# A change to a kernel

A Trainium2 kernel in raw Bass. Each change is traced through the code before it is run; then its result is given, and at the end why.

## The inputs

From the reference program:

~~~python
D_MODEL = 1024
BATCH = 1
SEQ = 256
DEPTH = 2
GRID_W = 64
CTX_LEN = 256
N_EVEN = (DEPTH + 1) // 2
N_ODD = DEPTH // 2
EPS = 1e-6
ROPE_HEAD_DIM = 64
ROPE_FREQS = ROPE_HEAD_DIM // 4
ROPE_BASE = 10000.0
SC_WIDTH = D_MODEL // 2
DA_HEADS = 4
DA_HEAD_DIM = ROPE_HEAD_DIM
DA_V_DIM = 2 * DA_HEAD_DIM
DA_QK_WIDTH = DA_HEADS * 2 * DA_HEAD_DIM
DA_WIDTH = DA_HEADS * DA_V_DIM
Q_BLOCK = 128
EVEN_SPLITS = (SC_WIDTH, 2 * SC_WIDTH, 3 * SC_WIDTH, 3 * SC_WIDTH + DA_QK_WIDTH, 3 * SC_WIDTH + 2 * DA_QK_WIDTH)
EVEN_IN = 3 * SC_WIDTH + 2 * DA_QK_WIDTH + DA_WIDTH
EVEN_OUT = SC_WIDTH + DA_WIDTH
POOL_WINDOWS = (2, 4, 8, 16)
POOL_RADII = tuple(w // 2 for w in POOL_WINDOWS)
POOL_GROUPS = 4
POOL_WIDTH = D_MODEL // 2
POOL_GROUP_DIM = POOL_WIDTH // POOL_GROUPS
RET_HEADS = 4
RET_QK_DIM = ROPE_HEAD_DIM
RET_V_DIM = 2 * RET_QK_DIM
RET_QK_WIDTH = RET_HEADS * RET_QK_DIM
RET_WIDTH = RET_HEADS * RET_V_DIM
RET_CHUNK = 128
ODD_OUT = POOL_WIDTH + RET_WIDTH
CHUNK = 64
def setup_inputs(seed=0):
    out = dict(first_inputs(seed))
    for name, value in second_inputs(seed + 1).items():
        if name != "x":
            out[name + "_2"] = value
    return out
def setup_inputs(seed=0):
    import zlib
    import numpy as np
    out = dict(_drawn_inputs(seed))
    spreads = {}
    factors = {'da_q_norm': 8.0,
     'da_k_norm': 8.0,
     'da_lq1': 8.0,
     'da_lk1': 8.0,
     'da_lq2': 8.0,
     'da_lk2': 8.0,
     'da_subln_g': 5.304,
     'pool_scale': 5.709,
     'ret_gn_g': 8.0,
     'ffn_conv_b': 8.0,
     'gdn_norm_w_2': 8.0,
     'hgrn_lb_logits_2': 8.0,
     'hgrn_norm_w_2': 8.0,
     'gla_w_gk2_2': 3.185,
     'gla_b_gk_2': 8.0,
     'gla_norm_w_2': 22.282}
    for name, (base, spread) in spreads.items():
        noise = np.random.default_rng([zlib.crc32(name.encode()), seed]).standard_normal(out[name].shape)
        drawn = base * np.exp(spread * noise) if base else spread * noise
        out[name] = __import__('jax').numpy.asarray(drawn.astype(out[name].dtype))
    for name, factor in factors.items():
        out[name] = (out[name] * factor).astype(out[name].dtype)
    return out
~~~

## The kernel

This version passes the check below. Parts that the changes do not touch are left out, as marked.

~~~python
from contextlib import ExitStack
import numpy as np
import concourse.bass as bass
from concourse import mybir
ACT = mybir.ActivationFunctionType
ALU = mybir.AluOpType
AXX = mybir.AxisListType.X
F32 = mybir.dt.float32
F32R = mybir.dt.float32r
I32 = mybir.dt.int32
D = 1024
KC = 8
# ... lines 13 to 24 left out
def token(key, sem, value, when=0.0):
    return (key, sem, value, when)
# ... lines 27 to 34 left out
    for _, count in instruction.ins.outs[0].ap[1:]:
        n *= count
    return n
class Engine:
    def __init__(self, engine, sem, fixed=0.0, rate=0.0):
        self.engine = engine
        self.sem = sem
        self.fixed, self.rate = fixed, rate
        self.count = 0
        self.clock = 0.0
        self.passed = {}
    def wait(self, *tokens):
        for tok in tokens:
# ... lines 48 to 52 left out
            key, sem, value, when = tok
            self.clock = max(self.clock, when)
            if self.passed.get(key, 0) < value:
                self.engine.wait_ge(sem, value)
# ... lines 57 to 60 left out
    def done(self, instruction, half=False):
        self.count += 1
        instruction.then_inc(self.sem, 1)
# ... lines 64 to 67 left out
    def last(self):
        return token(id(self), self.sem, self.count, self.clock + HOP)
class ScalarEngine(Engine):
    def activation(self, out, src, func, **kw):
# ... lines 72 to 77 left out
        return self.engine.activation(out, src, func, **kw)
    def __call__(self, *tokens):
        self.before = self.clock
# ... lines 81 to 83 left out
    def dma_start(self, dst, src):
        return self.engine.dma_start(dst, src)
class TensorEngine(Engine):
# ... lines 87 to 89 left out
    def matmul(self, out, lhs, rhs, **kw):
        instruction = self.engine.matmul(out, lhs, rhs, **kw)
        n, m = columns_out(instruction), 1
        for _, count in instruction.ins.ins[1].ap[1:]:
# ... lines 94 to 97 left out
    def transpose(self, out, src, ident):
        self.clock += 0.11
        return self.engine.transpose(out, src, ident)
class Slot:
    def __init__(self, t, free=()):
        self.t = t
        self.free = list(free)
        self.held = False
# ... lines 106 to 108 left out
class Pair:
    def __init__(self, hi, lo, at=None):
        self.hi, self.lo, self.at = hi, lo, at
class Ring:
    def __init__(self, slots):
        self.slots = list(slots)
# ... lines 115 to 118 left out
    def take(self):
        free = [s for s in self.slots if not s.held]
        assert free, "no slot is free"
        s = min(free, key=lambda s: ready_at(s.free))
        self.slots.remove(s)
        self.slots.append(s)
# ... lines 125 to 131 stand in the diff
        sem = lambda name: ctx.enter_context(nc.semaphore(name))
        self.sem = sem
        self.pe = TensorEngine(nc.tensor, sem("pe_done"))
        self.act = ScalarEngine(nc.scalar, sem("act_done"), 0.1, 0.00083)
        self.dve = Engine(nc.vector, sem("dve_done"), 0.07, 0.00105)
        self.pool = Engine(nc.gpsimd, sem("pool_done"), 0.15, 0.0021)
        self.dma_clock = 0.0
        self.sp = Engine(nc.sync, None)
        self.banks = [Slot(ctx.enter_context(nc.psum_tensor(f"bank{i}", [128, 512], F32))) for i in range(8)]
        self.plan = plan
        self.phase_tok = []
        self.raws, self.splits = [], []
# ... lines 144 to 150 stand in the diff
        self.side = None
        self.small_free = []
        self.sides = []
        self.pending_split = None
        self.enough = 99
    def sb(self, name, shape, dt=F32, ctx=None):
        self.named += 1
        return (ctx or self.ctx).enter_context(self.nc.sbuf_tensor(f"{name}_{self.named}", shape, dt))
# ... lines 159 to 163 left out
    def arrival(self, key, sem, value, size, *after):
        self.dma_clock = max([self.dma_clock] + [ready_at(t) for t in after]) + size / 350e3
        return token(key, sem, value, self.dma_clock + 2.0)
    def beside(self, *gens):
        for g in gens:
            self.sides.append([0.0, g])
# ... lines 170 to 184 left out
    def tick(self):
        self.prepare_units()
        self.step()
    def until(self, condition):
        while not condition():
            self.prepare_units()
# ... lines 191 to 201 left out
    def claim(self, ring, n=1):
        while not ring.ready(n):
            yield True
        slots = [ring.take() for _ in range(n)]
# ... lines 206 to 213 left out
    def add_split(self, hi, lo, free, units=None):
        slot = Slot((hi, lo), free)
        slot.limit = None if units is None else self.used + units
        self.splits.append(slot)
    def add_weight_buffers(self, nraw, nsplit, ctx, units=None):
        for _ in range(nraw):
            r = Slot(self.sb("raw", [128, 2048], ctx=ctx), self.phase_tok)
            r.sem = self.sem(f"raw_in{len(self.raws)}")
            r.loads = 0
            self.raws.append(r)
        for _ in range(nsplit):
            self.add_split(self.sb("whi", [128, 1024], F32R, ctx=ctx), self.sb("wlo", [128, 1024], F32R, ctx=ctx),
                           self.phase_tok, units)
    def load_blocks(self):
        while self.loaded < len(self.plan) and any(not r.held for r in self.raws):
            slot = [r for r in self.raws if not r.held][0]
            self.raws.remove(slot)
            self.raws.append(slot)
            slot.held = True
            kind, src = self.plan[self.loaded]
            dst = slot.t[:, :].rearrange("p (k c) -> p k c", k=BLOCK_ROWS[kind])
            self.sp(slot.free).dma_start(dst, src).then_inc(slot.sem, 16)
            slot.loads += 1
            arrived = self.arrival(("raw", id(slot)), slot.sem, 16 * slot.loads, 1 << 20, slot.free)
            self.block[self.loaded] = (slot, arrived)
            self.loaded += 1
    def split_slot(self):
        now = max(self.pe.clock, self.act.clock)
        last = lambda s: s.limit is not None and s.limit <= self.split_n + LAST
        self.splits = [s for s in self.splits if s.limit is None or s.held or self.split_n < s.limit]
        free = [s for s in self.splits if not s.held]
        return min(free, key=lambda s: (not last(s), max(now, ready_at(s.free)), s.limit is None)) if free else None
    def split_hi(self):
        u = self.split_n
        raw, arrived = self.block[u // 2]
        kind, j = self.plan[u // 2][0], u % 2
        out = self.split_slot()
        self.splits.remove(out)
        self.splits.append(out)
        out.held = True
        if kind == "cols":
            src = raw.t[:, :].rearrange("p (k c) -> p k c", k=8)[:, :, 128 * j:128 * j + 128]
            hi, lo = [a[:, :].rearrange("p (k c) -> p k c", k=8) for a in out.t]
        else:
            src = raw.t[:, 1024 * j:1024 * j + 1024]
            hi, lo = [a[:, :] for a in out.t]
        t_hi = self.act.done(self.act(arrived, out.free).activation(hi, src, ACT.Copy))
        self.split_n += 1
        self.pending_split = (u, out, raw, arrived, src, hi, lo, t_hi)
    def split_lo(self):
        u, out, raw, arrived, src, hi, lo, t_hi = self.pending_split
        self.pending_split = None
        e = self.dve if max(self.dve.clock, ready_at(t_hi)) + 1.15 < max(self.pool.clock, ready_at(t_hi)) + 2.3 + POOL_LATER else self.pool
        t_lo = e.done(e(arrived, out.free, t_hi).tensor_tensor(lo, src, hi.bitcast(F32), ALU.subtract))
        self.units[u] = (out, t_lo)
        if u % 2:
            raw.release(raw.read, t_lo)
            self.load_blocks()
        raw.read = t_lo
    def can_split(self):
        self.load_blocks()
        if self.pending_split or self.split_n >= 2 * len(self.plan) or self.split_n // 2 not in self.block:
# ... lines 276 to 278 left out
    def prepare_units(self, most=99):
        if len(self.units) >= self.enough:
            return
        end = self.split_n + most
        while self.split_n < end or self.pending_split:
            if self.pending_split and ready_at(self.pending_split[-1]) <= max(self.pe.clock, self.dve.clock, self.pool.clock):
                self.split_lo()
            elif self.split_n < end and self.can_split() and ready_at(self.block[self.split_n // 2][1]) <= max(self.pe.clock, self.act.clock):
                self.split_hi()
            else:
                break
    def unit(self):
        self.load_blocks()
        while self.used not in self.units:
            if self.pending_split:
                self.split_lo()
            else:
                self.split_hi()
        self.used += 1
        return self.units.pop(self.used - 1)
    def raw_block(self):
# ... lines 300 to 306 stand in the diff
    return [("cols", w[:, c:c + 256].rearrange("(k p) c -> p k c", p=128)) for c in range(c0, c0 + ncols, 256)]
def plan_rows(w, r0, nrows):
    return [("rows", w[r:r + 256, :].rearrange("(k p) c -> p k c", p=128)) for r in range(r0, r0 + nrows, 256)]
def plan_tokv(w, c0):
    return [("tokv", w[512 * i:512 * i + 512, c0:c0 + 512].rearrange("(k p) c -> p k c", p=128)) for i in range(2)]
# ... lines 312 to 317 left out
NPARAM = sum(n for _, n in PARAMS)
CONSTS = [("ident", 128), ("upper", 128), ("blk2", 2), ("ropec", 256), ("ropes", 256)]
NCONST = sum(n for _, n in CONSTS)
# ... lines 321 to 326 left out
def rsqrt_small(core, out, src, scale, eps, *after, arg=None):
    arg = out if arg is None else arg
    tok = core.dve.done(core.dve(*after).tensor_scalar(arg, src, scale, eps, ALU.mult, ALU.add))
# ... lines 330 to 332 left out
class Norm:
    def __init__(self, core, n, sums, bank, squares, acc):
        self.core, self.n, self.sums, self.bank = core, n, sums, bank
        self.nt = n // 128
        self.squares, self.acc = squares, acc
        self.k = 0
    def chunk(self, x, tok):
        core, n = self.core, self.n
        act, dve, acc = core.act, core.dve, self.acc
        if self.k == 0:
            self.q_tok = act.done(act(tok, acc.free).activation(acc.t[:, 0:n], x, ACT.Square))
            self.x0, self.s_tok = x, tok
        else:
            s = self.squares.take()
            t = act.done(act(tok, s.free).activation(s.t[:, 0:n], x, ACT.Square))
            if self.sums:
                first = self.x0 if self.k == 1 else acc.t[:, 256:512]
                self.s_tok = dve.done(dve(tok, self.s_tok, acc.free).tensor_tensor(acc.t[:, 256:512], first, x, ALU.add))
            adder = core.pool if self.k < KC - 2 else dve
            self.q_tok = adder.done(adder(t, self.q_tok).tensor_tensor(acc.t[:, 0:n], acc.t[:, 0:n], s.t[:, 0:n], ALU.add))
            s.release(self.q_tok)
        self.k += 1
    def sum_partitions(self):
        acc, core = self.acc, self.core
        e = core.pe(self.s_tok, self.bank.free)
        first = True
        if self.sums:
            for i in range(self.nt):
                e.matmul(self.bank.t[:, 8 + i:9 + i], acc.t[:, 256 + 128 * i:384 + 128 * i], core.ones[:, 0:1],
                         start=first, stop=True, skip_group_check=True)
                first = False
        core.pe(self.q_tok)
        for i in range(self.nt):
            ins = e.matmul(self.bank.t[:, i:i + 1], acc.t[:, 128 * i:128 * i + 128], core.ones[:, 0:1],
                           start=first, stop=True, skip_group_check=True)
            first = False
        self.done = core.pe.done(ins)
        acc.release(self.done)
    def spread(self, tok, col_ap, bank, c0, nt=None):
        pe = self.core.pe
        e = pe(tok, bank.free)
        for i in range(nt or self.nt):
            ins = e.matmul(bank.t[:, c0 + 128 * i:c0 + 128 * i + 128], col_ap[:, i:i + 1].to_broadcast([128, 128]),
                           self.core.ident, start=(i == 0), stop=True, skip_group_check=True)
        return pe.done(ins)
# ... lines 378 to 393 left out
def cols_group(core, outs, starts, xh, xl, chunk_tok, *after, n=512):
# ... lines 395 to 397 left out
    for k in range(KC):
        for i, (out, start, (slot, split)) in enumerate(zip(outs, starts, units)):
            e = core.pe(chunk_tok(k), split)
            hi, lo = [a[:, 128 * k:128 * k + 128] for a in slot.t]
            ins = triple(e, out, hi, lo, xh[:, k, 0:n], xl[:, k, 0:n], start and k == 0, k == KC - 1)
            if k == KC - 1:
                done.append(core.pe.done(ins))
# ... lines 405 to 411 left out
class Rows:
    def __init__(self, core, outs, starts, nk, tail=2):
        self.ntail = tail
        self.core, self.outs, self.starts, self.nk = core, outs, starts, nk
        self.k = 0
        self.tail = []
    def chunk(self, yh, yl, *after):
        core = self.core
        slot, split = core.unit()
        if self.k >= self.nk - self.ntail:
            self.tail.append((slot, split, yh, yl, list(after)))
            self.k += 1
            return None
        for f, out in enumerate(self.outs):
            e = core.pe(split, *after)
            hi, lo = [a[:, 128 * f:128 * f + 128] for a in slot.t]
            ins = triple(e, out, hi, lo, yh, yl, self.starts[f] and self.k == 0, False)
            if f < KC - 1:
                core.tick()
        done = core.pe.done(ins)
        slot.release(done)
        core.tick()
        self.k += 1
        return done
    def last(self, f):
        for slot, split, yh, yl, after in self.tail:
# ... lines 438 to 445 left out
def setup(core, params, consts):
    core.par_t = core.sb("params", [128, NPARAM])
    core.con_t = core.sb("consts", [128, NCONST])
    core.in_sem = core.sem("small_in")
    core.in_n = 0
    core.par = columns(core.par_t, PARAMS)
    core.con = columns(core.con_t, CONSTS)
    core.ident = core.con["ident"]
    core.upper = core.con["upper"]
    core.sp().dma_start(core.par_t[:, :], params).then_inc(core.in_sem, 16)
    core.sp().dma_start(core.con_t[:, :], consts).then_inc(core.in_sem, 16)
    core.small = core.arrival("small", core.in_sem, 32, 1 << 19)
    core.ones_t = core.sb("ones", [128, 128])
    core.ones = core.ones_t
    core.ones_tok = core.dve.done(core.dve().memset(core.ones_t[:, :], 1.0))
    core.small_t = core.sb("small", [128, 64])
    core.vectors = core.sb("vectors", [128, 8])
    core.vectors_free = None
    core.exponent = core.sb("exponent", [128, 16])
    core.exponent_tok = core.pool.done(core.pool().memset(core.exponent[:, :], -0.5))
def load_small(core, dst, src, name):
# ... lines 467 to 473 stand in the diff
    def into_columns(b, slot, tok):
        e = pe(tok, core.small, cols.free)
        for f in range(2):
            c = 4 * b + 2 * f
            ins = e.matmul(cols.t[:, c:c + 2], slot.t[0:2, 128 * f:128 * f + 128], core.ident[0:2, 0:2],
# ... lines 479 to 482 left out
    for b in range(8):
# ... lines 484 to 486 left out
        e = pe(arrived, sc_tok, bank.free)
        for k in range(KC):
            ins = e.matmul(bank.t[0:2, 0:256], sc[:, k, :], w[:, k, :], start=(k == 0), stop=(k == KC - 1))
        done = pe.done(ins)
        raw.release(done)
        core.load_blocks()
        slot = stage.take()
        tok = act.done(act(done, slot.free).activation(slot.t[0:2, 0:256], bank.t[0:2, 0:256], ACT.Copy))
        bank.release(tok)
# ... lines 496 to 501 stand in the diff
    tok = dve.done(dve(done, core.small).tensor_tensor(mod[0][:, :, 0:16], p, b, ALU.add))
    cols.release(tok)
    return tok
def modulation_buffers(core, ctx):
    return ([Slot(core.sb(f"modw{i}", [128, 512], ctx=ctx)) for i in range(3)],
            [Slot(core.sb(f"modacc{i}", [128, 512], ctx=ctx)) for i in range(2)])
def modulation_rest(core, w, acc, mod, mod_w, sc, sc_tok):
    dve, pe, sp = core.dve, core.pe, core.sp
    sems = [core.sem(f"modw_in{i}") for i in range(3)]
    steps = [(0, c0, 2) for c0 in range(2048, 6144, 512)]
    steps += [(1, c0, 2 if c0 < 2048 else 1) for c0 in range(0, 6144, 512)]
    loads = [(l, c0, k) for l, c0, _ in steps for k in range(KC)]
    arrived = {}
    def load(n):
        if n < len(loads):
            l, c0, k = loads[n]
            s = w[n % 3]
            sp(s.free).dma_start(s.t[:, :], mod_w[l, 128 * k:128 * k + 128, c0:c0 + 512]).then_inc(sems[n % 3], 16)
            arrived[n] = core.arrival(("modw", n % 3), sems[n % 3], 16 * (n // 3 + 1), 1 << 18, s.free)
# ... lines 521 to 523 left out
    for l, c0, nv in steps:
        tok = [acc[0].free, acc[1].free]
        for k in range(KC):
            yield arrived[n]
            for v in range(nv):
                e = dve(arrived[n], sc_tok, tok[v])
                if k == 0:
                    ins = e.tensor_scalar(acc[v].t[:, :], w[n % 3].t[:, :], sc[:, k, v:v + 1], None, ALU.mult)
                else:
                    ins = e.scalar_tensor_tensor(out=acc[v].t[:, :], in0=w[n % 3].t[:, :], scalar=sc[:, k, v:v + 1],
# ... lines 534 to 551 left out
        tok = dve.done(dve(done).tensor_tensor(
            mod[l][:, 0:nv, f0:f0 + 4], bank.t[:, 0:4 * nv].rearrange("p (v f) -> p v f", v=nv), b, ALU.add))
# ... lines 554 to 556 left out
class Attention:
    def __init__(self, core, ctx, yh, yl, tmp):
        self.core, self.yh, self.yl, self.tmp = core, yh, yl, tmp
        sb = lambda name, shape: core.sb(name, shape, ctx=ctx)
        slots = lambda name, n, shape: Ring([Slot(sb(f"{name}{i}", shape), core.phase_tok) for i in range(n)])
        self.q = slots("att_q", 2, [128, 512])
        self.kx = slots("att_k", 2, [128, 512])
        self.shuf = slots("att_shuf", 1, [128, 256])
        self.p = slots("att_p", 4, [128, 512])
        self.pt = slots("att_pt", 1, [128, 4, 256])
        self.ptc = slots("att_ptc", 1, [128, 2, 256])
        self.v = sb("att_v", [128, 4, 512])
        self.v_tok = []
        self.small = slots("att_small", 2, [128, 56])
        self.rope = sb("att_rope", [128, 4, 256])
        self.cols = sb("att_cols", [128, 8])
        self.heads = {}
    def prepare(self):
        core, dve, par, con = self.core, self.core.dve, self.core.par, self.core.con
# ... lines 576 to 592 left out
        core, act, dve, pool = self.core, self.core.act, self.core.dve, self.core.pool
# ... lines 594 to 616 left out
    def head(self, h):
        core, act, dve, pe, side = self.core, self.core.act, self.core.dve, self.core.pe, self.core.side
# ... lines 619 to 635 left out
        _, r_tok = rsqrt_small(core, s[:, 8:16], stat.t[:, 8:16], 1.0 / 64, 1e-6, done, sm.free)
# ... lines 637 to 639 left out
        src = s[:, 8:16].rearrange("p (t m) -> p t m", t=4).unsqueeze(3).to_broadcast([128, 4, 2, 64])
# ... lines 641 to 655 left out
        for job in ("lat0", "lat1", "ctx"):
# ... lines 657 to 696 left out
            else:
# ... lines 698 to 710 left out
                for m in range(2):
# ... lines 712 to 714 left out
                    sc = s[:, 4 + m:8 + m:2]
# ... lines 716 to 787 left out
class Conv:
    def __init__(self, core, ctx, yh, yl):
        self.core, self.yh, self.yl = core, yh, yl
        self.c = Ring([Slot(core.sb(f"conv_c{i}", [128, 512], ctx=ctx), core.phase_tok) for i in range(2)])
        self.pad = core.sb("conv_pad", [128, 2, 258], ctx=ctx)
        self.pad_free = core.pool.done(core.pool(core.phase_tok).memset(self.pad[:, :, :], 0.0))
        self.held = []
# ... lines 795 to 801 left out
        core, dve = self.core, self.core.dve
# ... lines 803 to 815 left out
        core, dve, act = self.core, self.core.dve, self.core.act
# ... lines 817 to 828 left out
def modulate_chunks(core, x, n, groups, rows, done, out, t_ring, toks):
    act, dve, pool = core.act, core.dve, core.pool
    stage = []
    for k in range(KC + 1):
        if k < KC:
            t = t_ring.take()
            tok = dve.done(dve(done, t.free).tensor_tensor(t.t[:, 0:n], x[:, k, 0:n], rows.t[:, 0:n], ALU.mult))
            t_u = [pool.done(pool(tok, mtok).tensor_scalar(t.t[:, cs], t.t[:, cs], a[:, k:k + 1], b[:, k:k + 1], ALU.mult, ALU.add))
                   for cs, a, b, mtok in groups]
            stage.append((t, act.done(act(t_u).activation(out.hi[:, k, 0:n], t.t[:, 0:n], ACT.Copy))))
        if k:
            t, t_hi = stage[k - 1]
            t_lo = dve.done(dve(t_hi).tensor_tensor(out.lo[:, k - 1, 0:n], t.t[:, 0:n], out.hi[:, k - 1, 0:n].bitcast(F32), ALU.subtract))
            t.release(t_lo)
            toks.append(t_lo)
        yield
# ... lines 845 to 847 left out
def rms_small(core, norm, eps):
    s, n = core.small_t, norm.nt
    t_s, tok = rsqrt_small(core, s[:, 0:n], norm.bank.t[:, 0:n], 1.0 / D, eps, norm.done, core.small_free)
    norm.bank.release(t_s)
    return tok
def spread_rows(core, norm, tok, bank, rows, count, first=0):
    done = norm.spread(tok, core.small_t[:, first:first + count], bank, 0, count)
    core.small_free = [done]
    tok = core.act.done(core.act(done, rows.free).activation(rows.t[:, 0:128 * count], bank.t[:, 0:128 * count], ACT.Copy))
    bank.release(tok)
    return tok
# ... lines 859 to 869 left out
    hi_tok, toks = {}, []
    core.enough = 4 * 256 // n if norm else 99
# ... lines 872 to 929 left out
def enter_rms(core, norm, x, n, raw, raw_toks, out, groups, banks, stat_bank, row_bank, rows, t_ring, pairs):
    act, dve = core.act, core.dve
    norm.bank = stat_bank
    wide = n == 512
    small, chunk_tok, ends = [], [], {}
    def stats():
        norm.sum_partitions()
        small.append(rms_small(core, norm, 1e-6))
        core.enough = 99
        core.prepare_units(2)
    def spread():
        row_tok = spread_rows(core, norm, small[0], row_bank, rows, n // 128)
        small.append(modulate_chunks(core, x, n, groups, rows, row_tok, out, t_ring, chunk_tok))
        for _ in range(EARLY):
            next(small[1])
# ... lines 945 to 950 left out
    done = raw_group(core, outs, raw, raw_toks, n, stats, spread, [b.free for b in banks])
    for _ in small[1]:
        core.prepare_units()
    s, r = core.vectors, rows.t
    rows.free = []
# ... lines 956 to 967 left out
    def correct(n, first, second):
# ... lines 969 to 972 left out
        for half, i in enumerate((first, second)):
            tok = dve.done(dve(tok).tensor_tensor(a.t[:, 256 * half:256 * half + 256], banks[i].t[:, 0:256], r[:, 0:256], ALU.mult))
        banks[second].release(tok)
        for half, i in enumerate((first, second)):
# ... lines 977 to 979 left out
    def finished(n, bank, tok, row_reader):
        ends[n] = (bank, tok)
        if len(ends) == 2:
            core.vectors_free = [tok]
            rows.release(row_reader, chunk_tok[-1])
    core.beside(*([correct_wide(i) for i in range(2)] if wide else [correct(n, *p) for n, p in enumerate(pairs)]))
    return ends, chunk_tok
# ... lines 987 to 989 left out
def layer0(core, x2, x_tok, A, B, mod, modab, mod_w, sc, modbuf):
    pe, act, dve = core.pe, core.act, core.dve
    par = core.par
    def groups(half, toks):
        return [(slice(256 * v, 256 * v + 256), modab[:, 0, half, v, :], mod[0][:, v, 24 * half:24 * half + 8], toks[v])
                for v in range(2)]
    def gated(g0):
        def update(f, src, done):
            for v in range(2):
                cs = slice(256 * v, 256 * v + 256)
                tok = dve.done(dve(done, core.mod_tok[(0, g0 // 8)]).scalar_tensor_tensor(
                    out=x2[:, f, cs], in0=src[:, cs], scalar=mod[0][:, v, g0 + f:g0 + f + 1], in1=x2[:, f, cs],
# ... lines 1002 to 1004 left out
    with ExitStack() as ph:
        xh, xl = A.hi, A.lo
        yh, yl = B.hi[:, :, 0:512], B.lo
        core.y_tok = {}
        tmp = Ring([Slot(core.sb(f"tmp{i}", [128, 512], ctx=ph)) for i in range(6)])
        side_banks = core.banks[4:8]
        main = Ring(core.banks[0:4])
        core.side = Ring(side_banks)
        att = Attention(core, ph, yh, yl, tmp)
        conv = Conv(core, ph, yh, yl)
        sc_tok = act.done(act(core.small).activation(sc[:, :, 0], par["c"], ACT.Silu))
        sc_tok = act.done(act().activation(sc[:, :, 1], par["cc"], ACT.Silu))
# ... lines 1017 to 1032 stand in the diff
        for h in range(2):
            att.project(h, "q", banks[h], done[h])
        def tiles(handler, js):
            for j in js:
                bank = core.obtain(main)
                handler(j, bank, cols_tile(core, bank.t[:, :], xh, xl, True, bank.free))
        tiles(lambda j, bank, done: att.project(j, "k", bank, done), (0, 1))
        core.beside(att.head(0), att.head(1))
        banks = [core.obtain(main) for _ in range(4)]
        for part in range(4):
            dones = tokv_unit(core, banks, part, 4, xh, xl, *[b.free for b in banks])
        att.values(banks, dones)
        tiles(conv.c_tile, (0, 1))
        tiles(conv.x_tile, (0, 1))
        tiles(lambda j, bank, done: att.project(j, "q", bank, done), (2, 3))
        tiles(lambda j, bank, done: att.project(j, "k", bank, done), (2, 3))
        core.beside(att.head(2), att.head(3))
# ... lines 1050 to 1054 left out
        ab = [scale_cols(core, modab[:, 0, 1, v, :], par["n2g"][:, 0:8], mod[0][:, v, 32:40], core.mod_tok[(0, 4)],
                         core.mod_tok[(0, 3)]) for v in range(2)]
        core.until(main.all_free)
        banks = core.banks[0:4]
        ends = cols_group(core, [b.t[:, :] for b in banks], [True] * 4, yh, yl, core.mixed, *[b.free for b in banks])
        core.until(core.side.all_free)
        core.side = Ring([])
        def last(f):
            if f >= 4:
                ends.append(cols_tile(core, core.banks[f].t[:, :], yh, yl, True, core.banks[f].free))
            return ends[f]
        norm = Norm(core, 512, False, None, tmp, tmp.take())
        halves512 = [slice(0, 256), slice(256, 512)]
        raw_toks = finish(core, last, core.banks, lambda f: core.banks[f].t, gated(16), norm, x2, 512, 1, A,
                          [(halves512[v], modab[:, 0, 1, v, :]) for v in range(2)], [mod[0][:, v, 24:32] for v in range(2)], ab)
        core.mark()
    with ExitStack() as ph:
        more = core.sb("ffn_h", [128, NF - 16, 512], ctx=ph)
        over = [core.over(f"ffn_h_{part}", [128, 8, 512], at) for part, at in zip(("hi", "lo"), A.at)]
        h = [part[:, j, :] for part in over for j in range(8)]
# ... lines 1075 to 1078 left out
        tmp = Ring([Slot(core.sb(f"tmp{i}", [128, 512], ctx=ph), core.phase_tok) for i in range(4)])
        rows = Slot(core.sb("rows", [128, 512], ctx=ph), core.phase_tok)
        ends, chunk_tok = enter_rms(core, norm, x2, 512, A, raw_toks, B, groups(1, ab), core.banks[0:4], core.banks[4],
                                    core.banks[5], rows, tmp, None)
        core.side = Ring(core.banks[7:8])
# ... lines 1084 to 1129 left out
        core.side = Ring([])
        rows = Rows(core, [b.t[:, :] for b in core.banks], [True] * 8, NF)
# ... lines 1132 to 1138 left out
        norm = Norm(core, 512, False, None, tmp, tmp.take())
        ab = [scale_cols(core, modab[:, 1, 0, v, :], par["n1g"][:, 8:16], mod[1][:, v, 8:16], core.mod_tok[(1, 1)],
# ... lines 1141 to 1170 left out
    rows = Rows(core, outs, starts, NF, 4)
# ... lines 1172 to 1249 left out
class Retention:
    def __init__(self, core, ctx, yh, yl, tmp, tables, gate, tab, spare):
        self.core, self.yh, self.yl, self.tmp = core, yh, yl, tmp
        sb = lambda name, shape: core.sb(name, shape, ctx=ctx)
        self.q = spare[:, 0:2, :]
        self.k = sb("ret_k", [128, 2, 512])
        self.v = sb("ret_v", [128, 4, 512])
        self.mask = sb("ret_mask", [128, 4, 4, 256])
        self.am = Ring([Slot(sb(f"ret_a{i}", [128, 4, 256]), core.phase_tok) for i in range(2)])
        self.shuf = Ring([Slot(spare[:, 2 + i, :]) for i in range(2)])
        self.gate = gate
        self.lg = sb("ret_lg", [128, 8])
        self.s = Ring([Slot(sb(f"ret_s{i}", [128, 8]), core.phase_tok) for i in range(2)])
        self.tab, self.tables = tab, tables
        self.q_tok, self.k_tok, self.v_tok, self.mask_tok, self.gate_tok = {}, {}, [], {}, {}
    def load_tables(self, free):
        core = self.core
        for s in self.shuf.slots:
            s.free = list(free)
        s = core.sem("ret_tab_in")
        src = self.tables.rearrange("p (a b) -> p a b", a=12)
        core.sp(free).dma_start(self.tab[0], src[:, 0:8, :]).then_inc(s, 16)
        core.sp().dma_start(self.tab[1], src[:, 8:12, :]).then_inc(s, 16)
        self.tab_tok = core.arrival("ret_tab", s, 32, 3 << 19, free)
    def masks(self):
        core, act, dve, pool = self.core, self.core.act, self.core.dve, self.core.pool
# ... lines 1276 to 1295 left out
        core, dve, pool = self.core, self.core.dve, self.core.pool
# ... lines 1297 to 1306 left out
        core, act, dve, pe, side = self.core, self.core.act, self.core.dve, self.core.pe, self.core.side
# ... lines 1308 to 1311 left out
        toks = []
        banks = yield from core.claim(side, 2)
# ... lines 1314 to 1367 left out
class Pooling:
    def __init__(self, core, ctx, yh, yl, tmp, pool_w, counts, inv, inv_free):
        self.core, self.yh, self.yl, self.tmp = core, yh, yl, tmp
        self.w = core.sb("pool_w", [128, 4, 128], ctx=ctx)
        self.inv = inv
        s = core.sem("pool_in")
        core.sp(core.phase_tok).dma_start(self.w[:, :, :], pool_w.rearrange("g c d -> c g d")).then_inc(s, 16)
        core.sp(inv_free).dma_start(self.inv[:, :, :], counts.rearrange("p (g t) -> p g t", g=4)).then_inc(s, 16)
        self.in_tok = core.arrival("pool_in", s, 32, 3 << 18, inv_free)
        self.pad = [core.sb(f"pool_v{g}", [128, 272], ctx=ctx) for g in range(4)]
        self.sum = [core.sb(f"pool_s{i}", [128, 272], ctx=ctx) for i in range(2)]
        self.sum_free = core.phase_tok
        self.zero = None
        for g in range(4):
            self.zero = core.pool.done(core.pool(core.phase_tok).memset(self.pad[g][:, :], 0.0))
    def group(self, g, bank, c, done):
        core, act, dve, pe, pool = self.core, self.core.act, self.core.dve, self.core.pe, self.core.pool
# ... lines 1385 to 1389 left out
        src, n, width = v, 1, 272
        free = self.sum_free
        for step in range(g + 1):
# ... lines 1393 to 1395 left out
            src, n = dst, 2 * n
# ... lines 1397 to 1410 left out
        core.y_tok[g] = t_lo
def layer1(core, x2, A, B, raw_toks, ab, mod, modab, norm, d, main_banks, side_banks):
# ... lines 1413 to 1419 left out
    with ExitStack() as ph:
# ... lines 1421 to 1425 left out
        core.y_tok = {}
        tmp = Ring([Slot(core.sb(f"tmp{i}", [128, 512], ctx=ph), core.phase_tok) for i in range(4)])
        core.side = Ring(side_banks)
        ret = Retention(core, ph, yh, yl, tmp, d["ret_tables"], x2[:, 0:4, 256:512], tab, spare)
        rows = tmp.take()
        groups = [(slice(256 * v, 256 * v + 256), modab[:, 1, 0, v, :], mod[1][:, v, 0:8], ab[v]) for v in range(2)]
        ends, chunk_tok = enter_rms(core, norm, x2, 512, B, raw_toks, A, groups, main_banks, side_banks[0], side_banks[1],
# ... lines 1433 to 1458 left out
        rotate_q(bank, cols_group(core, outs, starts, xh, xl, chunk_tok.__getitem__, bank.free, n=256))
        banks = [core.obtain(main) for _ in range(4)]
        for part in range(4):
# ... lines 1462 to 1477 left out
        rows = Rows(core, outs, starts, 8)
# ... lines 1479 to 1484 left out
        core.side = Ring(side_banks[3:4])
        norm = Norm(core, 256, False, None, tmp, tmp.take())
        ab = scale_cols(core, modab[:, 1, 1, 0, :], par["n2g"][:, 8:16], mod[1][:, 0, 32:40], core.mod_tok[(1, 4)], core.mod_tok[(1, 3)])
# ... lines 1488 to 1492 left out
    with ExitStack() as ph:
        tmp = Ring([Slot(core.sb(f"tmp{i}", [128, 256], ctx=ph), core.phase_tok) for i in range(6)])
        rows = Slot(core.sb("rows", [128, 512], ctx=ph), core.phase_tok)
        core.add_weight_buffers(0, 3, ph, 3 * NF)
        core.side = Ring([])
        ends, chunk_tok = enter_rms(core, norm, x2, 256, A, raw_toks, B, [(all256, modab[:, 1, 1, 0, :], mod[1][:, 0, 24:32], ab)],
                                    side_banks, main_banks[0], main_banks[1], rows, tmp, [(0, 2), (1, 3)])
        rows = ffn_256(core, side_banks, main_banks, B, ends, chunk_tok, conv_combine(core, tmp, 1), ph)
        toks = finish(core, rows.last, main_banks, half_ap(main_banks), gated(40), None, x2, 256, 2, A, [(all256, None)], None)
# ... lines 1502 to 1532 left out
def enter_norm(core, norm, x, raw, raw_toks, out, gain, bias, banks, stat_bank, row_bank, rows, t_ring, pairs):
    act, dve = core.act, core.dve
    norm.bank = stat_bank
    small, chunk_tok, x_toks, ends = [], [], [], {}
    def stats():
        norm.sum_partitions()
        small.append(layer_norm_small(core, norm))
        core.enough = 99
        core.prepare_units(2)
    def spread():
        row_tok = spread_rows(core, norm, small[0], row_bank, rows, 4, 4)
        small.append(normalize_chunks(core, x, gain, bias, rows, row_tok, out, t_ring, chunk_tok, x_toks))
        for _ in range(EARLY):
            next(small[1])
# ... lines 1547 to 1549 left out
    for _ in small[1]:
# ... lines 1551 to 1576 left out
class Gdn:
    def __init__(self, core, ctx, j, d, yh, yl, tmp, con2, o):
        self.core, self.j, self.yh, self.yl, self.tmp, self.con2 = core, j, yh, yl, tmp, con2
        sb = lambda name, shape: core.sb(name, shape, ctx=ctx)
        slots = lambda name, n, shape: Ring([Slot(sb(f"{name}{i}", shape), core.phase_tok) for i in range(n)])
        self.wba = sb("gdn_wba", [128, 8, 16])
        s = core.sem(f"gdn_ba{j}")
        core.sp(core.phase_tok).dma_start(self.wba[:, :, :], d["gdn_w_in_2"][j][:, 4096:4112].rearrange("(k p) c -> p k c", p=128)).then_inc(s, 16)
        self.ba_in = core.arrival(f"gdn_ba{j}", s, 16, 1 << 16)
        self.g = sb("gdn_g", [128, 8, 16])
        self.qkv = slots("gdn_qkv", 6, [128, 2, 256])
        self.o = o
        self.o_tok = {}
        self.sum_tok = None
        self.work = slots("gdn_work", 2, [128, 4992])
        self.held = {}
    def gates(self, x, x_tok):
        core, act, dve, pe = self.core, self.core.act, self.core.dve, self.core.pe
# ... lines 1595 to 1629 left out
        core, act, dve = self.core, self.core.act, self.core.dve
# ... lines 1631 to 1654 left out
    def pair(self, p):
        core, act, dve, pe, pool, side = self.core, self.core.act, self.core.dve, self.core.pe, self.core.pool, self.core.side
        ident, ones, con2, g = core.ident, core.ones, self.con2, self.g
        while not self.sum_tok or any((which, p) not in self.held for which in range(3)):
# ... lines 1659 to 1676 left out
        XF = carve(2, 4, 128)
# ... lines 1678 to 1761 left out
        t_x = dve.done(dve(t_p).tensor_tensor(X[:, 1, :, :], eye, P32, ALU.subtract))
        flat = lambda w: X[:, w, :, :].rearrange("p i c -> p (i c)")
        x_tok = dve.done(dve(t_x).transpose(flat(0), flat(1)))
        for lv in range(1, 5):
# ... lines 1766 to 1784 left out
            t_x = dve.done(dve(done).tensor_tensor(flat(0), flat(0), b.t[:, 0:128], ALU.subtract))
            b.release(t_x)
            x_tok = dve.done(dve(t_x).transpose(flat(1), flat(0)))
# ... lines 1788 to 1811 left out
        for r in (0, 2):
            r1, r2 = slice(32 * r, 32 * r + 32), slice(32 * r + 32, 32 * r + 64)
            t = dve.done(dve(done, t_c).tensor_scalar(XF[r2, 0, :, r1], b.t[r2, 0:128].rearrange("p (i c) -> p i c", i=4), -1.0, None, ALU.mult))
            x_tok = dve.done(dve(done, t_c).tensor_scalar(XF[r1, 1, :, r2], b2.t[r1, 0:128].rearrange("p (i c) -> p i c", i=4), -1.0, None, ALU.mult))
# ... lines 1816 to 1832 left out
        x_tok = dve.done(dve(done).tensor_scalar(XF[lo, 1, :, up], b.t[lo, 0:256].rearrange("p (i c) -> p i c", i=4), -1.0, None, ALU.mult))
# ... lines 1834 to 1883 left out
        _, t = rsqrt_small(core, sm[:, 36:40], sm[:, 32:36], 1.0 / 128 ** 2, 1e-6, t)
# ... lines 1885 to 1931 left out
def block_ffn(core, i, x, raw, out, raw_toks, norm, main_banks, side_banks):
    par = core.par
    cols = lambda name: par[name][:, 8 * i:8 * i + 8]
    with ExitStack() as ph:
        tmp = Ring([Slot(core.sb(f"tmp{n}", [128, 256], ctx=ph), core.phase_tok) for n in range(6)])
        rows = Slot(core.sb("rows", [128, 512], ctx=ph), core.phase_tok)
        core.add_weight_buffers(0, 3, ph, 3 * NF)
        ends, chunk_tok, _ = enter_norm(core, norm, x, raw, raw_toks, out, cols("mlg"), cols("mlb"), side_banks, main_banks[0],
                                        main_banks[1], rows, tmp, [(0, 2), (1, 3)])
        rows = ffn_256(core, side_banks, main_banks, out, ends, chunk_tok, swiglu_combine(core, tmp), ph)
        norm = Norm(core, 256, True, None, tmp, core.acc)
# ... lines 1943 to 1946 left out
def enter_mixer(core, i, x, raw, out, raw_toks, norm, main_banks, side_banks, tmp):
    par = core.par
    cols = lambda name: par[name][:, 8 * i - 8:8 * i]
    rows = tmp.take()
    ends, chunk_tok, x_toks = enter_norm(core, norm, x, raw, raw_toks, out, cols("flg"), cols("flb"), main_banks, side_banks[0],
# ... lines 1952 to 1963 left out
        core.y_tok = {}
        tmp = Ring([Slot(core.sb(f"tmp{n}", [128, 512], ctx=ph), core.phase_tok) for n in range(6)])
        core.side = Ring(side_banks)
# ... lines 1967 to 1987 left out
        norm, raw_toks = out_rows(core, i, x, inp, y, main_banks, tmp, 3)
    norm, raw_toks = block_ffn(core, i, x, inp, y, raw_toks, norm, main_banks, side_banks)
    return inp, y, raw_toks, norm
class Decay:
    def __init__(self, core, ctx, work):
        self.core = core
        self.work = [Slot(core.sb(f"decay{i}", [128, 6976], ctx=ctx), core.phase_tok) for i in range(work)]
        self.free = Ring(self.work)
# ... lines 1996 to 2006 left out
    def levels(self, w):
# ... lines 2008 to 2031 left out
        _, c_tok = yield from compact(w.k, w.q, eye, [q_tok, k_tok])
# ... lines 2033 to 2156 left out
def layer_hgrn(core, i, d, x, raw, out, raw_toks, norm, main_banks, side_banks):
    act, dve, pool = core.act, core.dve, core.pool
    par = core.par
    with ExitStack() as ph:
# ... lines 2161 to 2169 left out
        ends, _ = enter_mixer(core, i, x, raw, out, raw_toks, norm, main_banks, side_banks, tmp)
# ... lines 2171 to 2248 left out
def layer_gla(core, i, d, x, raw, out, raw_toks, norm, main_banks, side_banks):
    act, dve, pool, pe = core.act, core.dve, core.pool, core.pe
    par = core.par
    with ExitStack() as ph:
# ... lines 2253 to 2259 left out
        s = core.sem("gla_in")
        core.sp(core.phase_tok).dma_start(wgk[:, :, :], d["gla_w_in_2"][0][:, 3072:3088].rearrange("(k p) c -> p k c", p=128)).then_inc(s, 16)
        core.sp().dma_start(wgk2[:, :], d["gla_w_gk2_2"][0]).then_inc(s, 16)
# ... lines 2263 to 2330 left out
def plan_layer0(d):
    ev, up, down = d["ev_w_in"][0], d["ffn_w_up"][0], d["ffn_w_down"][0]
    plan = plan_cols(d["mod_w"][0], 0, 2048)
    plan += plan_cols(ev, 1536, 256) + plan_cols(ev, 2048, 256) + plan_tokv(ev, 2560)
    plan += plan_cols(ev, 512, 256) + plan_cols(ev, 1024, 256) + plan_cols(ev, 1792, 256) + plan_cols(ev, 2304, 256)
    plan += plan_cols(ev, 0, 256) + plan_cols(ev, 768, 256) + plan_cols(ev, 1280, 256) + plan_cols(ev, 256, 256)
    plan += plan_cols(d["ev_w_out"][0], 0, 1024)
    for j in range(NF // 2):
        plan += plan_cols(up, 256 * j, 256) + plan_cols(up, FF + 256 * j, 256)
    return plan + plan_rows(down, 0, FF)
def plan_layer1(d):
    od, up, down = d["od_w_in"][0], d["ffn_w_up"][1], d["ffn_w_down"][1]
    plan = plan_cols(od, 768, 256) + plan_cols(od, 512, 256) + plan_tokv(od, 1024) + plan_cols(od, 1536, 512)
    plan += plan_cols(od, 256, 256) + plan_cols(od, 0, 256)
    for r in (512, 768, 256, 0):
        plan += plan_rows(d["od_w_out"][0], r, 256)
    return plan + plan_ffn(up, down)
def plan_ffn(up, down):
    plan = []
# ... lines 2350 to 2359 left out
def build_first(core, d, x2, x_tok, A):
    with ExitStack() as blk:
        B = operand_pair(core, "b", 4, blk)
        mod = [core.sb(f"mod{l}", [128, 2, 48], ctx=blk) for l in range(2)]
        modab = core.sb("mod_ab", [128, 2, 2, 2, 8], ctx=blk)
        sc = core.sb("silu_c", [128, 8, 2], ctx=blk)
        modbuf = modulation_buffers(core, blk)
        norm, raw_toks, ab = layer0(core, x2, x_tok, A, B, mod, modab, d["mod_w"], sc, modbuf)
        return layer1(core, x2, A, B, raw_toks, ab, mod, modab, norm, d, core.banks[0:4], core.banks[4:8])
# ... lines 2369 to 2378 left out
def build_second(core, d, consts2, x, A, x_toks, layers=4):
    with ExitStack() as blk:
        con2 = core.sb("consts2", [128, NCONST2], ctx=blk)
        s = core.sem("consts2_in")
        core.sp(core.phase_tok).dma_start(con2[:, :], consts2).then_inc(s, 16)
# ... lines 2384 to 2417 left out
def plan_hgrn(d, i):
    w = d["hgrn_w_in_2"][0]
    plan = plan_cols(w, 0, 512) + plan_cols(w, 1024, 512) + plan_cols(w, 512, 512) + plan_cols(w, 1536, 512)
    plan += plan_tokv(w, 2048) + plan_tokv(w, 2560) + plan_cols(w, 3072, 1024)
    return plan + plan_rows(d["hgrn_w_out_2"][0], 0, 1024) + plan_ffn2(d, i)
def plan_gla(d, i):
    w = d["gla_w_in_2"][0]
    plan = plan_cols(w, 512, 512) + plan_cols(w, 0, 512) + plan_tokv(w, 1024) + plan_tokv(w, 1536) + plan_cols(w, 2048, 1024)
    return plan + plan_rows(d["gla_w_out_2"][0], 0, 1024) + plan_ffn2(d, i)
def plan_gdn(d, i, j):
    w = d["gdn_w_in_2"][j]
    plan = []
    for p in range(4):
        for which in range(3):
            plan += plan_cols(w, 1024 * which + 256 * p, 256)
    plan += plan_cols(w, 3072, 1024)
    return plan + plan_rows(d["gdn_w_out_2"][j], 0, 1024) + plan_ffn2(d, i)
def plan_second(d, layers=4):
    plan = []
    for i in range(layers):
        plan += plan_gdn(d, i, i // 3) if i % 3 == 0 else plan_hgrn(d, i) if i == 1 else plan_gla(d, i)
    return plan
def plan_ffn2(d, i):
    return plan_ffn(d["ffn_w_in_2"][i], d["ffn_w_down_2"][i])
def pack_columns(inputs):
# ... lines 2443 to 2463 left out
    return np.ascontiguousarray(np.concatenate([parts[name] for name, _ in PARAMS], axis=1))
# ... lines 2465 to 2473 left out
def shape_constants():
# ... lines 2475 to 2485 left out
    }
    return np.ascontiguousarray(np.concatenate([parts[name].astype(np.float32) for name, _ in CONSTS], axis=1))
WEIGHTS = [
    "mod_w", "ev_w_in", "ev_w_out", "ffn_w_up", "ffn_w_down", "od_w_in", "od_w_out", "pool_w", "gdn_w_in_2",
    "gdn_w_out_2", "hgrn_w_in_2", "hgrn_w_out_2", "gla_w_in_2", "gla_w_gk2_2", "gla_w_out_2", "ffn_w_in_2", "ffn_w_down_2",
# ... lines 2491 to 2504 stand in the diff
            core.sp(toks[k]).dma_start(out[:, k, :], x2[:, k, 0:256]).then_inc(out_done, 16)
        core.sp(token("out_done", out_done, 16 * KC))
def kernel(**inputs):
    import concourse.bacc as bacc
    from concourse.bass_utils import run_bass_kernel_spmd
# ... lines 2510 to 2523 left out
~~~

## The check

Each version is built for the chip and then run in the instruction-level simulator with its race detector on. The run must end, and the outputs must be finite and agree with the reference within bounds. A version can fail by a data race, a semaphore race, a deadlock, NaN or inf, wrong values, a read of memory that it has not written, or a refusal by the build. The simulator fills memory that was never written with NaN and refuses most reads of bytes that still belong to an earlier tile.

## Change 1, to the kernel above

~~~diff
--- before.py
+++ after.py
@@ -125,7 +125,7 @@
         s.held = True
         return s
 class Core:
-    def __init__(self, nc, ctx, plan):
+    def __init__(self, nc, ctx, plan, whole=0):
         self.nc = nc
         self.ctx = ctx
         self.named = 0
@@ -144,7 +144,7 @@
         self.add_weight_buffers(NRAW, NSPLIT, ctx)
         self.loaded = 0
         self.block = {}
-        self.split_n = 0
+        self.split_n = 2 * whole
         self.units = {}
         self.used = 0
         self.mod_tok = {}
@@ -300,7 +300,6 @@
         self.load_blocks()
         b = self.used // 2
         self.used += 2
-        self.split_n = self.used
         return self.block[b]
 BLOCK_ROWS = {"cols": 8, "rows": 2, "tokv": 4}
 def plan_cols(w, c0, ncols):
@@ -467,7 +466,7 @@
     s = core.sem(name)
     core.sp().dma_start(dst, src).then_inc(s, 16)
     return (name, s, 16)
-def modulation_start(core, mod, sc, sc_tok, stage, banks):
+def modulation_start(core, mod, sc, sc_tok, stage, banks, between):
     pe, act, dve = core.pe, core.act, core.dve
     cols = core.banks[7]
     before = None
@@ -496,6 +495,9 @@
         if before:
             into_columns(*before)
         before = (b, slot, tok)
+        if b in between:
+            between[b]()
+        core.prepare_units()
     done = into_columns(*before)
     p = cols.t[:, 0:32].rearrange("p (f v) -> p v f", v=2)
     b = core.par["mod_b"][:, 0:16].unsqueeze(1).to_broadcast([128, 2, 16])
@@ -1017,16 +1019,20 @@
         att.prepare()
         norm = Norm(core, 512, False, core.banks[5], tmp, tmp.take())
         for k in range(KC):
-            norm.chunk(x2[:, k, :], x_tok)
-        norm.sum_partitions()
+            norm.chunk(x2[:, k, :], x_tok[k // 2])
         rows = tmp.take()
-        r_done = spread_rows(core, norm, rms_small(core, norm, 1e-6), core.banks[4], rows, 4)
-        m_tok = modulation_start(core, mod, sc, sc_tok, att.p, core.banks[0:2])
+        state = []
+        def stats():
+            norm.sum_partitions()
+            state.append(rms_small(core, norm, 1e-6))
+        def spread():
+            state.append(spread_rows(core, norm, state[0], core.banks[4], rows, 4))
+        m_tok = modulation_start(core, mod, sc, sc_tok, att.p, core.banks[0:2], {3: stats, 5: spread})
         ab = [scale_cols(core, modab[:, 0, 0, v, :], par["n1g"][:, 0:8], mod[0][:, v, 8:16], m_tok) for v in range(2)]
         core.beside(modulation_rest(core, *modbuf, mod, mod_w, sc, sc_tok))
         chunk_tok = []
-        for _ in modulate_chunks(core, x2, 512, groups(0, ab), rows, r_done, A, tmp, chunk_tok):
-            pass
+        for _ in modulate_chunks(core, x2, 512, groups(0, ab), rows, state[1], A, tmp, chunk_tok):
+            core.prepare_units()
         rows.release(chunk_tok[-1])
         banks = [main.take() for _ in range(2)]
         done = cols_group(core, [b.t[:, :] for b in banks], [True] * 2, xh, xl, chunk_tok.__getitem__, *[b.free for b in banks])
@@ -2491,14 +2497,20 @@
 ]
 def program(nc, params, consts, consts2, x_t, ctx_t, out_t, d):
     with ExitStack() as ctx:
-        core = Core(nc, ctx, plan_layer0(d) + plan_layer1(d) + plan_second(d))
+        core = Core(nc, ctx, plan_layer0(d) + plan_layer1(d) + plan_second(d), 8)
         setup(core, params, consts)
         x2 = core.sb("x", [128, 8, 512])
-        x_in, out_done = core.sem("x_in"), core.sem("out_done")
-        core.act().dma_start(x2[:, :, 0:256], x_t.rearrange("(k p) t -> p k t", p=128)).then_inc(x_in, 16)
-        core.act().dma_start(x2[:, :, 256:512], ctx_t.rearrange("(k p) t -> p k t", p=128)).then_inc(x_in, 16)
+        out_done = core.sem("out_done")
+        core.load_blocks()
+        x_tok = []
+        for i in range(4):
+            x_in = core.sem(f"x_in{i}")
+            for v, src in enumerate((x_t, ctx_t)):
+                part = src.rearrange("(k p) t -> p k t", p=128)[:, 2 * i:2 * i + 2, :]
+                core.sp().dma_start(x2[:, 2 * i:2 * i + 2, 256 * v:256 * v + 256], part).then_inc(x_in, 16)
+            x_tok.append(core.arrival(f"x_in{i}", x_in, 32, 1 << 19))
         A = operand_pair(core, "a", 8, ctx)
-        toks = build_first(core, d, x2, core.arrival("x_in", x_in, 32, 1 << 21), A)
+        toks = build_first(core, d, x2, x_tok, A)
         toks = build_second(core, d, consts2, x2, A, toks)
         out = out_t.rearrange("(k p) t -> p k t", p=128)
         for k in range(KC):
~~~

### Trace

1. The diff, hunk by hunk.
- `Core.__init__` gains `whole=0`.
- `split_n` starts at `2 * whole`.
- `raw_block` no longer sets `self.split_n = self.used`.
- `modulation_start` takes `between`; each of its 8 trips may call `between[b]()` and then `core.prepare_units()`.
- `layer0`: `x_tok` is indexed `k // 2`. Norm statistics (bank 5, `small_t`) move into trip 3, and the row spread (bank 4, `rows`) into trip 5. `modulate_chunks` takes `state[1]` and calls `prepare_units` between chunks.
- `program`: `Core(..., 8)`; `core.load_blocks()` runs early; x loads as eight DMAs on SP over four semaphores `x_in0..3`.

2. Unit numbering. `plan_cols(d["mod_w"][0], 0, 2048)` gives 2048/256 = 8 blocks, plan entries 0..7. `split_n` starts at 16, so the first split has `u // 2` = 8, which is the `ev` block at column 1536. `raw_block` uses `b = self.used // 2`, so `used` runs 0, 2, ... 16 over eight trips. After the last trip `unit()` asks for 16, the first key that `split_lo` stores in `self.units`. The removed assignment would have pulled `split_n` back to `used`; its final value was 16 too. The numbers agree.

3. Could early splits take raw slots that a later `raw_block` needs, so that `self.block[b]` is missing? `load_blocks` issues strictly by `self.loaded`. At trip b, blocks 0..b-1 have been released by `raw.release(done)`, so block b is loaded before any block above it can hold a slot. Trip 0: blocks 0.. were loaded in `program`. Trip 4: block 4 was loaded no later than the release of block 3. Trip 7: the same. `can_split` refuses while `self.split_n // 2 not in self.block`, so block 8 is split only once its DMA has been emitted. NRAW is left out, but the argument holds for any count of at least one.

4. Could ACT, now holding a split of block 8 among the modulation copies, wait for ever? `split_hi` waits on `arrived` and `out.free`. Block 8's DMA on SP waits `slot.free`, the PE token of an earlier trip, which needs earlier ACT copies through `bank.free`. Every token comes from an instruction already emitted, and each engine issues in emission order, so the wait graph points only backwards. No cycle.

5. Split data. ACT writes `hi`, with `t_hi`; DVE or Pool waits `arrived, out.free, t_hi` and writes `lo`; odd units do `raw.release(raw.read, t_lo)`, so a reload follows both subtractions. `raw.read` was set by the even unit on the same slot, as units go in sequence. Could `split_slot()` return None in `unit()`? A missing unit means no later one is prepared, because units are made in order; the only held slots are then those in use, as before. The `limit` fields of the initial slots are None because `units` is None, so the new starting value of `split_n` expires none.

6. x loads. Chunk pair i: `x2[:, 2 * i:2 * i + 2, 256 * v:256 * v + 256]`, for v = 0 and 1, each adding 16; the token waits for 32. Two DMAs share one semaphore, but the Trainium skill's DMA page says only the full increment proves arrival, and 32 is the sum of both fulls. Chunk 0 reads under `x_tok[0]`, chunk 3 under `x_tok[1]`, chunk 7 under `x_tok[3]`: i = 3 loads k = 6 and 7. Each key `x_in{i}` is distinct, so the `passed` cache cannot skip one. No semaphore is incremented again after its wait. The partition stays in dim 0 and the last dim runs contiguously for 256 elements, so the operands are legal. The early `load_blocks` starts with empty `phase_tok`, so nothing in the printed lines blocks SP before x.

7. Other readers of x2. `modulate_chunks` on DVE waits for `row_tok` and `t.free`, for no x token. That follows the ACT copy, the spread on PE, `rms_small`, `self.done`, then `q_tok`. The `q_tok` chain includes every Square: k = 0 through `acc`, k = 1..5 through Pool, k = 6, 7 through DVE, each waiting t and the previous `q_tok`. Each Square waited for its own x token, so all four semaphores stand behind `row_tok`. Any use of `x_tok` in left-out lines cannot be judged; the printed ones only index it.

8. Statistics inside the loop. At b = 3, after `before = (b, slot, tok)`, `norm.sum_partitions()` writes bank 5; the modulation matmuls write banks 0 and 1, and `into_columns` writes bank 7. At b = 5 the spread writes bank 4. Does a `start` there clear bits of an open accumulation? The Trainium skill's PSUM page limits the clear to one bank, and each sc group closes at `k == KC - 1` before `between` runs. Bank 7, which persists across trips, is untouched.

9. Contents between trips 3 and 5. `small_t` is written by `rms_small`, read in `spread_rows` under `state[0]`. In between come modulation matmuls and copies, column matmuls, block loads and perhaps weight splits; none writes `small_t`. `state` is appended small token first, row token second, and trips 3 and 5 both occur in `range(8)`, so `state[1]` exists. The constants needed by the spread, `core.ident`, are covered: `into_columns` has already put `pe(tok, core.small, ...)` on PE. `core.ones` was set on DVE, before the DVE adds ending in `q_tok`.

10. Slots of `tmp`. Six: acc, one square at a time, then `rows`. The acc is released in `sum_partitions` with the PE token, so the later modulate slots wait for it; five remain while rows is held and modulation keeps at most two. `prepare_units` takes no tmp slot and does not call `step`, so it starts neither side generator nor `modulation_rest`. Stage slots come from `att.p`, a separate ring.

11. Space. No buffer is added; three semaphores are, net. The total number of semaphores cannot be formed from printed lines, but the growth is small.

12. Forecast. No fault was found. The riskiest new access is the early split of block 8 while modulation still consumes raw slots; ordered loading in `load_blocks` and `e(arrived, out.free, t_hi)` close it. The next riskiest, DVE reads of x2 without a direct x token, is closed by the `q_tok` chain. A pass is expected.

Verdict before the run: it passes the check (chance of passing: 89 in 100).

### Result

The version passed the check.

## Why change 1 passed

A near version failed with a semaphore race:

~~~text
SemaphoreRace: Activation (I-88) waits for semaphore $108 x_in >= 32, which can be met by SP (I-56) (incremented it to 16), SP (I-57) (incremented it to 32) and also by SP (I-62) (incremented it to 112), SP (I-63) (incremented it to 128): on hardware the wait may pass after either.
~~~

From that version to this one:

~~~diff
--- before.py
+++ after.py
@@ -2501,12 +2501,13 @@
         setup(core, params, consts)
         x2 = core.sb("x", [128, 8, 512])
-        x_in, out_done = core.sem("x_in"), core.sem("out_done")
+        out_done = core.sem("out_done")
         core.load_blocks()
         x_tok = []
         for i in range(4):
+            x_in = core.sem(f"x_in{i}")
             for v, src in enumerate((x_t, ctx_t)):
                 part = src.rearrange("(k p) t -> p k t", p=128)[:, 2 * i:2 * i + 2, :]
                 core.sp().dma_start(x2[:, 2 * i:2 * i + 2, 256 * v:256 * v + 256], part).then_inc(x_in, 16)
-            x_tok.append(core.arrival("x_in", x_in, 32 * i + 32, 1 << 19))
+            x_tok.append(core.arrival(f"x_in{i}", x_in, 32, 1 << 19))
         A = operand_pair(core, "a", 8, ctx)
         toks = build_first(core, d, x2, x_tok, A)
~~~

The near version broke at the x load. It is now eight DMAs from SP, in flight together, and each pair of chunks waits for its own part.

The near version put all eight on one `x_in` and waited for `32 * i + 32`. Its message shows the Activation wait `x_in >= 32` (likely the first Square, on chunk 0). I-56 and I-57 can meet it, but so can I-62 and I-63, which load the last pair. The Trainium skill's DMA page gives the rule: a DMA's up to 16 engines finish independently, so when DMAs in flight share a semaphore, a later one's increments can fill an earlier one's count. A partial threshold then proves nothing about particular bytes.

Here `x_in = core.sem(f"x_in{i}")` stands inside the loop. Each semaphore receives exactly two increments of 16, and `core.arrival(f"x_in{i}", x_in, 32, 1 << 19)` waits for the whole total, so no other DMA can meet the wait. The distinct key keeps the `passed` cache from skipping one. `norm.chunk(x2[:, k, :], x_tok[k // 2])` picks the matching semaphore. The earlier kernel was safe with one `x_in` because only two DMAs raised it and its one printed token was for their full 32.

The trace in hindsight. Step 6 decided it: two increments of 16 per semaphore, a wait for 32, nothing added afterwards, and `k // 2` mapping chunks 6 and 7 to i = 3. Step 7 carries it to the later DVE readers through the `q_tok` chain. Step 12 ranked the early split of block 8 as riskiest; the near version's run shows that the x semaphores were the place that broke. Step 3 leaves NRAW open and step 11 the semaphore total, both unprinted; the rest of `can_split`, which step 3 cites, is left out too. The pass settles these for the build and the simulator; no run on a chip is shown.

To carry over. When one load is split into several DMAs in flight with a wait per part, check that the wait counts in full that part's DMAs and every other increment of their semaphore, except those ordered after the wait or after all that it counts.
